# A change to a kernel

A Trainium2 kernel in Tile for eight cores. Each change is traced through the code before it is run; then its result is given, and at the end why.

## The inputs

From the reference program:

~~~python
D_MODEL = 1024
BATCH = 1
SEQ = 2048
DEPTH = 1
CHUNK = 64
LRU_WIDTH = 512
LRU_HEADS = 8
LRU_HEAD_DIM = LRU_WIDTH // LRU_HEADS
LRU_CONV_WIDTH = 4
LRU_C = 8.0
GMLP_WIDTH = 512
GMLP_GROUPS = 4
GMLP_GROUP_DIM = GMLP_WIDTH // GMLP_GROUPS
GMLP_BLOCK = 128
MIX_WIDTH = LRU_WIDTH + GMLP_WIDTH
IN_COLS = 2 * LRU_WIDTH + 2 * GMLP_WIDTH
D_FF = 3 * D_MODEL
FFN_CONV_WIDTH = 3
N_MOD = 6
EPS = 1e-6
kernel_name = "hybrid_rglru_gmlp_convffn_block"
_first_inputs = setup_float32
_narrow_inputs = setup_float32
~~~

The reference program's inputs, by name, type and shape, before any split over the cores:

~~~text
x: bfloat16 [1, 2048, 1024]
c: bfloat16 [1, 1024]
w_ada: bfloat16 [1, 1024, 6144]
b_ada: bfloat16 [1, 6144]
g_mix_pre: bfloat16 [1, 1024]
g_mix_post: bfloat16 [1, 1024]
w_in: bfloat16 [1, 1024, 2048]
conv_w: bfloat16 [1, 4, 512]
conv_b: bfloat16 [1, 512]
w_rgate: bfloat16 [1, 8, 64, 64]
b_rgate: bfloat16 [1, 8, 64]
w_igate: bfloat16 [1, 8, 64, 64]
b_igate: bfloat16 [1, 8, 64]
lru_a: bfloat16 [1, 512]
v_norm_g: bfloat16 [1, 512]
v_norm_b: bfloat16 [1, 512]
w_spatial: bfloat16 [1, 4, 128, 128]
b_spatial: bfloat16 [1, 4, 128]
g_lru_out: bfloat16 [1, 512]
g_gmlp_out: bfloat16 [1, 512]
w_out: bfloat16 [1, 1024, 1024]
g_ffn_pre: bfloat16 [1, 1024]
g_ffn_post: bfloat16 [1, 1024]
w_up: bfloat16 [1, 1024, 6144]
ffn_conv_w: bfloat16 [1, 3, 6144]
ffn_conv_b: bfloat16 [1, 6144]
w_down: bfloat16 [1, 3072, 1024]
~~~

## The kernel

This version passes the check below. Parts that the changes do not touch are left out, as marked.

~~~python
import contextlib
from concourse import bass, mybir
from concourse.libnrt import (
    TRN2_NUM_CORES_PER_NODE,
    PhysicalAddress,
    get_dma_mask_from_physical,
    logical_to_physical_core_id,
)
from concourse.masks import make_identity
AF = mybir.ActivationFunctionType
OP = mybir.AluOpType
F32 = mybir.dt.float32
BF = mybir.dt.bfloat16
AX = mybir.AxisListType
ET = mybir.EngineType
EPS = 1e-6
ALL8 = ("core_a", "core_b", "hbm")
EARLY = 6
def input_shard_spec():
    return {"c": (None, ALL8), "w_ada": (None, ALL8, None)}
def kernel(tc, ins, outs):
    nc = tc.nc
    ins = {k: v[:] for k, v in ins.items()}
    out = outs[0][:][0]
    x = ins["x"][0]
    groups = [list(range(8))]
    w_in, w_out, w_up, w_down = (ins[k][0] for k in ("w_in", "w_out", "w_up", "w_down"))
    w_ada = ins["w_ada"][0]
    sync_dep = mybir.DependencyInfo(mybir.DependencyClass.Sync, mybir.DependencyReason.DATA)
    with (
        tc.sbuf_pool(name="const", bufs=1) as cp,
        tc.sbuf_pool(name="ring", bufs=8) as wp,
        tc.sbuf_pool(name="work", bufs=2) as tp,
        tc.psum_pool(name="ps", bufs=8) as pp,
        contextlib.ExitStack() as stack,
        tc.manual_schedule(engines={ET.PE, ET.Activation, ET.DVE, ET.Pool, ET.SP}),
    ):
        mp = stack.enter_context(tc.sbuf_pool(name="mid", bufs=1))
        def ps(shape=(128, 512), dt=F32):
            return pp.tile(list(shape), dt, tag="ps", name="ps")
        def rows(ap):
            return ap.flatten().rearrange("(r p) -> r p", p=128)
        V, A, P, T = nc.vector, nc.scalar, nc.gpsimd, nc.tensor
        flight = []
        def stream(dst, src, after=None):
            d = nc.sync.dma_start(out=dst, in_=src)
            if len(flight) >= 3:
                tc.add_manual_dep(d.ins, flight[-3], sync_dep, reason="bounded queue")
            if after is not None:
                tc.add_manual_dep(d.ins, after, sync_dep, reason="after a send")
            flight.append(d.ins.name)
        def kmaj(w, c0, after=None, nm="wk"):
            t = wp.tile([128, 8, 512], BF, tag="w", name=nm)
            src = w[:, c0 : c0 + 512].rearrange("(k p) c -> p k c", p=128)
            stream(t[:, 0:4, :], src[:, 0:4, :])
            stream(t[:, 4:8, :], src[:, 4:8, :], after)
            return t
        def rmaj(w, r0, after=None, nm="wr"):
            t = wp.tile([128, 4, 1024], BF, tag="w", name=nm)
            src = w[r0 : r0 + 512, :].rearrange("(k p) c -> p k c", p=128)
            stream(t[:, 0:2, :], src[:, 0:2, :])
            stream(t[:, 2:4, :], src[:, 2:4, :], after)
            return t
        ones = cp.tile([128, 512], BF, name="ones")
# ... lines 65 to 82 stand in the diff
        def rowset(names, eng, nm):
            n = sum(k for _, k in names)
            t = mp.tile([n, 128], BF, name=nm)
            off, pos = {}, 0
            for name, k in names:
                eng.dma_start(out=t[pos : pos + k, :], in_=rows(ins[name]))
                off[name] = pos
                pos += k
            return t, off
        pE, offE = rowset(
            [("b_ada", 48), ("g_mix_pre", 8), ("conv_w", 16), ("conv_b", 4), ("b_rgate", 4), ("b_igate", 4)], P, "pE"
# ... lines 94 to 103 left out
        hall = cp.tile([128, 9, 16], BF, name="hall")
        V.memset(hall[:, 0, :], 0.0)
        wg = []
        for nm in ("w_rgate", "w_igate"):
            t = cp.tile([128, 4, 128], BF, name="bd_" + nm)
            V.memset(t[:], 0.0)
            wg.append(t)
        zeros = mp.tile([128, 256], F32, name="zeros")
        V.memset(zeros[:], 0.0)
        vpid = V.partition_id()
        mask = cp.tile([128, 1], F32, name="mask")
        V.tensor_copy(out=mask[:], in_=mrow[:, bass.ds(vpid, 1)])
        def tiny(nm, n=1, p=128, bufs=2):
            return tp.tile([p, n], F32, tag=nm, name=nm, bufs=bufs)
        def pw(dst, src):
            n = src.shape[-1]
            P.tensor_tensor(out=dst, in0=src, in1=mhalf[: src.shape[0], 0:n], op=OP.pow)
        def keep_busy(n):
            pw_ = ps()
            for _ in range(n):
                T.matmul(pw_[:], lhsT=ones[:, 0:128], rhs=ones[:], start=True, stop=True)
        keep_busy(8)
        cth = cp.tile([128, 1], F32, name="cth")
        A.activation(cth[:], c_t[:], AF.Tanh, scale=0.5)
        chalf = cp.tile([128, 1], F32, name="chalf")
# ... lines 129 to 152 stand in the diff
        s = cp.tile([128, 4], F32, name="s")
        s2 = cp.tile([128, 4], F32, name="s2")
        acc = cp.tile([128, 4], F32, name="acc")
        relu = cp.tile([128, 4], F32, name="relu")
        sp = cp.tile([128, 4], F32, name="sp")
        sp2 = cp.tile([128, 4], F32, name="sp2")
        spm4 = cp.tile([128, 4], F32, name="spm4")
        def softplus():
            yield V.tensor_scalar(out=d[:], in0=e[:], scalar1=2.0, scalar2=None, op0=OP.add)
# ... lines 162 to 165 left out
            for kk in (13, 11, 9, 7, 5, 3):
                yield V.scalar_tensor_tensor(
                    out=acc[:], in0=acc[:], scalar=1.0 / kk, in1=s2[:], op0=OP.add, op1=OP.mult
                )
            yield V.tensor_scalar(
                out=relu[:], in0=la[:], scalar1=-1.0, scalar2=0.0, op0=OP.mult, op1=OP.max
            )
            yield V.scalar_tensor_tensor(out=acc[:], in0=acc[:], scalar=1.0, in1=s[:], op0=OP.add, op1=OP.mult)
            yield V.scalar_tensor_tensor(
                out=sp[:], in0=acc[:], scalar=2.0, in1=relu[:], op0=OP.mult, op1=OP.add
            )
            yield V.tensor_scalar(out=sp2[:], in0=sp[:], scalar1=2.0, scalar2=None, op0=OP.mult)
            yield V.tensor_scalar(out=spm4[:], in0=sp[:], scalar1=-4.0, scalar2=None, op0=OP.mult)
        soft = softplus()
        def step(n):
            for _ in range(n):
                next(soft, None)
        xn = mp.tile([128, 2, 1024], BF, tag="m4b", name="xn")
        scr = tp.tile([128, 1024], BF, tag="scq", name="scq")
# ... lines 185 to 191 stand in the diff
            sa, sb, sc, r = sums[t]
            A.activation(scr[:, 0:512], xb[:, t, 0:512], AF.Square, accum_out=sa[:])
            V.scalar_tensor_tensor(
# ... lines 195 to 216 stand in the diff
        def transp(t):
            for k in range(8):
                T.transpose(bank(k, 4 + t * 128, 132 + t * 128), xn[:, t, k * 128 : (k + 1) * 128], ident[:])
# ... lines 220 to 228 stand in the diff
        step(1)
        V.tensor_tensor(out=sh1[:], in0=sh1[:], in1=colE("b_ada", 0, 16), op=OP.add)
        step(1)
        V.scalar_tensor_tensor(
# ... lines 233 to 259 stand in the diff
        stream(t[:, 0:4, :], src0[:, 0:4, :])
        stream(t[:, 4:8, :], src0[:, 4:8, :], trig0)
        win[0] = t
        for i, nm in enumerate(("w_rgate", "w_igate")):
            wv = ins[nm][0].rearrange("(b two) i j -> two i b j", two=2)
            for h in range(2):
                nc.sync.dma_start(out=wg[i][h * 64 : h * 64 + 64, :, h * 64 : h * 64 + 64], in_=wv[h])
        ada25 = wp.tile([128, 4096], BF, tag="w", name="ada25")
        for h in range(2):
            stream(ada25[:, h * 2048 : h * 2048 + 2048], w_ada[:, 2048 + h * 2048 : 4096 + h * 2048])
        win[3] = kmaj(w_in, 1536, None, "win3")
        win[2] = kmaj(w_in, 1024, None, "win2")
        win[1] = kmaj(w_in, 512, None, "win1")
        wout = {}
        wout[0] = rmaj(w_out, 0, None, "wout0")
        wsp = mp.tile([128, 4, 128], BF, name="wsp")
        P.dma_start(out=wsp[:], in_=ins["w_spatial"][0].rearrange("g i j -> i g j"))
        vnb = mp.tile([128, 512], BF, name="vnb")
        P.dma_start(out=vnb[:], in_=ins["v_norm_b"].broadcast_to([128, 512]))
        bsp = mp.tile([1, 512], BF, name="bsp")
        P.dma_start(out=bsp[:], in_=ins["b_spatial"].rearrange("a g i -> a (g i)"))
        pL, offL = rowset(
            [("g_mix_post", 8), ("g_ffn_pre", 8), ("g_ffn_post", 8), ("g_lru_out", 4), ("g_gmlp_out", 4),
             ("v_norm_g", 4)], P, "pL",
        )
        pb = mp.tile([96, 128], BF, name="pb")
        pc = mp.tile([96, 128], BF, name="pc")
        fcw = rows(ins["ffn_conv_w"])
        P.dma_start(out=pb[:], in_=fcw[0:96, :])
        P.dma_start(out=pc[0:48, :], in_=fcw[96:144, :])
        P.dma_start(out=pc[48:96, :], in_=rows(ins["ffn_conv_b"]))
        av = mp.tile([128, 4, 256], F32, name="av")
        qv = mp.tile([128, 4, 256], F32, name="qv")
        hl = mp.tile([128, 4, 256], F32, name="hl")
        Ac = mp.tile([128, 4, 256], F32, name="Ac")
        carry = cp.tile([128, 2, 4], F32, name="carry")
# ... lines 296 to 302 stand in the diff
                )
        def z_out(b):
            zbs[b] = tp.tile([128, 259], BF, tag="zb", name="zb")
            V.tensor_copy(out=zbs[b][:], in_=pz[b][:])
            V.tensor_scalar(out=zbs[b][:, 0:3], in0=zbs[b][:, 0:3], scalar1=mask[:], scalar2=None, op0=OP.mult)
        def conv_mm(b):
            pxs[b] = ps((128, 256))
            for k in range(4):
                T.matmul(
                    pxs[b][:], lhsT=dconv[:, b, k, :], rhs=zbs[b][:, k : k + 256], start=(k == 0), stop=(k == 3)
                )
        def conv_out(b):
            xcbs[b] = tp.tile([128, 256], BF, tag="xcb", name="xcb", bufs=4)
            V.tensor_scalar(out=xcbs[b][:], in0=pxs[b][:], scalar1=colE("conv_b", b), scalar2=None, op0=OP.add)
        def gates_mm(b):
            pgs[b] = ps((128, 2, 256))
            for i in range(2):
                T.matmul(pgs[b][:, i, :], lhsT=wg[i][:, b, :], rhs=xcbs[b][:], start=True, stop=True)
        def gate_act(b):
            tr = tp.tile([128, 256], F32, tag="tr", name="tr")
            A.activation(tr[:], pgs[b][:, 0, :], AF.Tanh, scale=0.5, bias=hb[:, b : b + 1])
            ti = tp.tile([128, 256], F32, tag="ti", name="ti")
            A.activation(ti[:], pgs[b][:, 1, :], AF.Tanh, scale=0.5, bias=hb[:, 4 + b : 5 + b])
            A.activation(av[:, b, :], tr[:], AF.Exp, scale=spm4[:, b : b + 1], bias=spm4[:, b : b + 1])
            A.activation(qv[:, b, :], tr[:], AF.Tanh, scale=sp2[:, b : b + 1], bias=sp2[:, b : b + 1])
            tis[b] = ti
        def gate_vec(b):
            V.scalar_tensor_tensor(
                out=hl[:, b, :], in0=tis[b][:], scalar=1.0, in1=xcbs[b][:], op0=OP.add, op1=OP.mult
            )
            V.scalar_tensor_tensor(
                out=hl[:, b, :], in0=av[:, b, :], scalar=1.0, in1=hl[:, b, :], op0=OP.add, op1=OP.mult
            )
        def decay_scan(b):
            V.tensor_tensor_scan(
                out=Ac[:, b, :], data0=av[:, b, :], data1=zeros[:], initial=1.0, op0=OP.mult, op1=OP.add
            )
        uT = mp.tile([128, 2, 4, 128], BF, name="uT")
        gT = mp.tile([128, 2, 4, 128], BF, name="gT")
        vn = mp.tile([128, 2, 512], BF, name="vn")
        pv, pu, pg = {}, {}, {}
        def v_mm(t, k0=0, k1=8):
            if k0 == 0:
                pv[t] = ps()
            for k in range(k0, k1):
                T.matmul(
                    pv[t][:], lhsT=hT[:, k, 32 + t * 128 : 160 + t * 128], rhs=win[3][:, k, :],
                    start=(k == 0), stop=(k == 7),
                )
        def c_mm(dst, t, w):
            dst[t] = ps((128, 4, 128))
            for b in range(4):
                for k in range(8):
                    T.matmul(
                        dst[t][:, b, :], lhsT=w[:, k, b * 128 : (b + 1) * 128],
                        rhs=hT[:, k, 32 + t * 128 : 160 + t * 128], start=(k == 0), stop=(k == 7),
                    )
        def colL(name, i=0, n=1):
            return cL[:, offL[name] + i : offL[name] + i + n]
        z_mm(0)
        z_mm(1)
# ... lines 364 to 401 stand in the diff
        wsT = mp.tile([128, 4, 128], BF, name="wsT")
# ... lines 403 to 435 stand in the diff
            A.activation(gv[t][:], pv[t][:], AF.Gelu_apprx_tanh)
            st = tp.tile([128, 6], F32, tag="st", name="st")
            V.bn_stats(out=st[:], in_=gv[t][:])
            mv[t] = tp.tile([128, 2], F32, tag="mv", name="mv")
            V.bn_aggr(out=mv[t][:], in_=st[:])
            ve = tiny("ve")
            V.tensor_scalar(out=ve[:], in0=mv[t][:, 1:2], scalar1=EPS, scalar2=None, op0=OP.add)
            rvs[t] = tiny("rv")
            pw(rvs[t][:], ve[:])
        def v_norm(t):
# ... lines 446 to 462 stand in the diff
            for g in range(4):
                T.matmul(
                    sms[t][:, g, :], lhsT=vn[:, t, g * 128 : (g + 1) * 128], rhs=wsT[:, g, :], start=True, stop=True
                )
        def gmlp(t):
            sm = tp.tile([128, 4, 128], BF, tag="h", name="sm")
            for g in range(4):
                V.scalar_tensor_tensor(
                    out=sm[:, g, :], in0=sms[t][:, g, :], scalar=colL("v_norm_g", g), in1=Tb[:, g, :],
# ... lines 472 to 478 stand in the diff
            for b in range(4):
                V.scalar_tensor_tensor(
                    out=h[:, b, :], in0=Ac[:, b, t * 128 : t * 128 + 128], scalar=hin[:, b : b + 1],
# ... lines 482 to 501 stand in the diff
        def fl(t):
            return t[:].rearrange("p b r -> p (b r)")
# ... lines 504 to 546 stand in the diff
        wo = {}
        def wo_mm(t):
            pss = ps((128, 2))
            banks_ = {}
            for part in range(2):
                for half in range(2):
# ... lines 553 to 559 stand in the diff
                    if half == 0:
                        for b in range(4):
                            T.matmul(
                                pss[:, part : part + 1], lhsT=ysq[:, part * 4 + b, t, :], rhs=ones[:, 0:1],
                                start=(b == 0), stop=(b == 3),
                            )
# ... lines 566 to 572 stand in the diff
                ssy, ry = tiny(f"ssy{part}"), tiny(f"ry{part}")
                V.tensor_scalar(
                    out=ssy[:], in0=pss[:, part : part + 1], scalar1=1.0 / 512, scalar2=EPS, op0=OP.mult, op1=OP.add
                )
                pw(ry[:], ssy[:])
                rys.append(ry)
                if part == 0:
                    for half in range(2):
                        hs = slice(half * 512, (half + 1) * 512)
                        A.activation(yo[:, hs], banks_[0, half][:], AF.Copy, scale=ry[:])
            yield
            for half in range(2):
                hs = slice(half * 512, (half + 1) * 512)
                V.scalar_tensor_tensor(
                    out=yo[:, hs], in0=banks_[1, half][:], scalar=rys[1][:], in1=yo[:, hs], op0=OP.mult, op1=OP.add
                )
# ... lines 589 to 595 stand in the diff
                if half == 0:
                    s1, ro = tiny("s1"), tiny("ro")
                    V.tensor_scalar(
                        out=s1[:], in0=ss[:, 0:1], scalar1=ss[:, 1:2], scalar2=1024 * EPS, op0=OP.add, op1=OP.add
                    )
                    pw(ro[:], s1[:])
            yield
            ss3 = tiny("ss3", 2)
            scq = tp.tile([128, 1024], BF, tag="scq", name="scq")
            for half in range(2):
                hs = slice(half * 512, (half + 1) * 512)
                V.scalar_tensor_tensor(
                    out=x2[:, t, hs], in0=yq[:, hs], scalar=ro[:], in1=xb[:, t, hs], op0=OP.mult, op1=OP.add
                )
                A.activation(scq[:, hs], x2[:, t, hs], AF.Square, accum_out=ss3[:, half : half + 1])
            yield
            s3, r2 = tiny("s3"), tiny("r2")
            V.tensor_scalar(
                out=s3[:], in0=ss3[:, 0:1], scalar1=ss3[:, 1:2], scalar2=1024 * EPS, op0=OP.add, op1=OP.add
            )
            pw(r2[:], s3[:])
# ... lines 617 to 622 left out
            A.activation(xn2[:, t, 512:1024], x2[:, t, 512:1024], AF.Copy, scale=r32[:])
        def h2(t):
            for half in range(2):
                bank_ = ps((128, 4, 128), BF)
                for k in range(4):
                    kk = half * 4 + k
# ... lines 629 to 663 stand in the diff
            m = n - 2
            halves = []
# ... lines 666 to 672 stand in the diff
                    )
                cv = tp.tile([128, 256], F32, tag=f"cv{q}", name="cv")
                A.activation(
                    cv[:, 0:m], pf[:, 2:n], AF.Identity, scale=fcol[:, 96 + fb : 97 + fb],
                    bias=fcol[:, 144 + fb : 145 + fb],
                )
                V.scalar_tensor_tensor(
                    out=cv[:, 0:m], in0=pf[:, 1 : n - 1], scalar=fcol[:, 48 + fb : 49 + fb], in1=cv[:, 0:m],
                    op0=OP.mult, op1=OP.add,
                )
                co = tp.tile([128, 256], BF, tag=f"co{q}", name="co")
                V.scalar_tensor_tensor(
                    out=co[:, 0:m], in0=pf[:, 0:m], scalar=fcol[:, fb : fb + 1], in1=cv[:, 0:m],
                    op0=OP.mult, op1=OP.add,
                )
                halves.append(co)
# ... lines 689 to 695 stand in the diff
        pend = None
        jobs = [(f, 130, 128) for f in range(EARLY)]
        jobs += [(f, 0, 132) for f in range(EARLY)]
        jobs += [(f, 0, 258) for f in range(EARLY, 24)]
        for i, job in enumerate(jobs):
            if i == EARLY:
                h2(0)
                V.tensor_copy(
                    out=h2T[:, :, 30:32],
                    in_=hall[:, bass.ds(vpid, 1), :].rearrange("p r (k c) -> p (r k) c", k=8),
                )
            nxt = ffn(*job)
            if i < EARLY:
                next(n0, None)
# ... lines 710 to 724 stand in the diff
            for c0, n in chunks:
                p_ = ps((128, n))
                for f in range(24):
                    T.matmul(
                        p_[:], lhsT=act[:, f, t * 128 : t * 128 + 128], rhs=wdn[f // 4][:, f % 4, c0 : c0 + n],
                        start=(f == 0), stop=(f == 23),
                    )
                pd.append(p_)
            return pd
        def final(t, pd):
            yo = tp.tile([128, 1024], F32, tag="yo", name="yo")
            ss = tiny("ssf", 3)
            for i, (c0, n) in enumerate(chunks):
                sc_ = tp.tile([128, 512], BF, tag="sc_", name="sc_")
                A.activation(sc_[:, 0:n], pd[i][:], AF.Square, accum_out=ss[:, i : i + 1])
                V.tensor_tensor(out=yo[:, c0 : c0 + n], in0=pd[i][:], in1=G2[:, c0 : c0 + n], op=OP.mult)
                if i == 1:
                    sab = tiny("sab")
                    V.tensor_scalar(
                        out=sab[:], in0=ss[:, 0:1], scalar1=ss[:, 1:2], scalar2=1024 * EPS, op0=OP.add, op1=OP.add
                    )
            s1, ro = tiny("s1"), tiny("ro")
            V.tensor_tensor(out=s1[:], in0=ss[:, 2:3], in1=sab[:], op=OP.add)
            pw(ro[:], s1[:])
            for half in range(2):
                hs = slice(half * 512, (half + 1) * 512)
# ... lines 751 to 785 stand in the diff
~~~

## The check

Each version is built for the chip and then run in the instruction-level simulator with its race detector on. The run must end, and the outputs must be finite and agree with the reference within bounds. A version can fail by a data race, a semaphore race, a deadlock, NaN or inf, wrong values, a read of memory that it has not written, or a refusal by the build. The simulator fills memory that was never written with NaN and refuses most reads of bytes that still belong to an earlier tile. Tile gives a tile its slot at its first write; tiles of one tag take their slots in the order in which the code first writes them, while other ready work may be reordered; a deadlock over slots is found when the kernel is built.

## Change 1, to the kernel above

~~~diff
--- before.py
+++ after.py
@@ -65,18 +65,36 @@
         V.memset(ones[:], 1.0)
         dum = cp.tile([128, 1], F32, name="dum")
         A.activation(dum[:], ones[:, 0:1], AF.Tanh)
+        parts, everys = [], []
+        for i, n in enumerate((16, 32)):
+            parts.append(cp.tile([128, n], F32, name=f"part{i}"))
+            everys.append(cp.tile([128, 8, n], F32, name=f"every{i}"))
+        class Gather:
+            def __init__(self, dst, name):
+                self.dst = dst
+                self.ctx = tc.collective(replica_groups=groups, shared_outs=[dst], sems=1, stream=name)
+                self.cc = self.ctx.__enter__()
+            def send(self, src):
+                cc = self.cc
+                (recv,) = cc.sems
+                inc = cc.remote_dma_broadcast_einops(self.dst, src, remote_sem=recv, repeat="R p f -> S p R f")
+                trig = cc.last_trigger
+                cc.wait_inc(recv, inc, acquire=[self.dst])
+                self.ctx.__exit__(None, None, None)
+                return getattr(trig, "ins", trig).name
+        x_mod0 = Gather(everys[0][:], "mod0")
         c_t = cp.tile([128, 1], BF, name="c_t")
         nc.sync.dma_start(out=c_t[:], in_=ins["c"].rearrange("a p -> p a"))
         ada01 = mp.tile([128, 2048], BF, tag="m4a", name="ada01")
         for h in range(2):
             nc.sync.dma_start(out=ada01[:, h * 1024 : h * 1024 + 1024], in_=w_ada[:, h * 1024 : h * 1024 + 1024])
-        apid = A.partition_id()
+        la = cp.tile([128, 4], BF, name="la")
         xb = cp.tile([128, 2, 1024], BF, name="xb")
         xh = mp.tile([4, 1024], BF, name="xh")
-        A.dma_start(out=xh[:], in_=x[bass.ds((apid * 256 + 2044) % 2048, 4), :])
+        spid = nc.sync.partition_id()
+        nc.sync.dma_start(out=xh[:], in_=x[bass.ds((spid * 256 + 2044) % 2048, 4), :])
         for t in (1, 0):
-            A.dma_start(out=xb[:, t, :], in_=x[bass.ds(apid * 256 + t * 128, 128), :])
-        la = cp.tile([128, 4], BF, name="la")
+            nc.sync.dma_start(out=xb[:, t, :], in_=x[bass.ds(spid * 256 + t * 128, 128), :])
         nc.sync.dma_start(out=la[:], in_=ins["lru_a"][0].rearrange("(b p) -> p b", p=128))
         ident = cp.tile([128, 128], BF, name="ident")
         make_identity(nc, ident[:])
@@ -129,24 +147,14 @@
         V.tensor_scalar(out=chalf[:], in0=c_t[:], scalar1=0.5, scalar2=None, op0=OP.mult)
         cact = cp.tile([128, 1], BF, name="cact")
         V.scalar_tensor_tensor(out=cact[:], in0=cth[:], scalar=1.0, in1=chalf[:], op0=OP.add, op1=OP.mult)
-        parts, everys = [], []
-        for i, n in enumerate((16, 32)):
-            parts.append(cp.tile([128, n], F32, name=f"part{i}"))
-            everys.append(cp.tile([128, 8, n], F32, name=f"every{i}"))
         def mod_mm(pm, src, b0, b1):
             for b in range(b0, b1):
                 T.matmul(pm[:, b : b + 1], lhsT=src[:, b * 128 : (b + 1) * 128], rhs=cact[:], start=True, stop=True)
-        def allgather(dst, src, stream_):
-            with tc.collective(replica_groups=groups, shared_outs=[dst], sems=1, stream=stream_) as cc:
-                (recv,) = cc.sems
-                inc = cc.remote_dma_broadcast_einops(dst, src, remote_sem=recv, repeat="R p f -> S p R f")
-                trig = cc.last_trigger
-                cc.wait_inc(recv, inc, acquire=[dst])
-            return getattr(trig, "ins", trig).name
         pm0 = ps((128, 16))
         mod_mm(pm0, ada01, 0, 16)
         V.tensor_copy(out=parts[0][:], in_=pm0[:, 0:16])
-        trig0 = allgather(everys[0][:], parts[0][:], "mod0")
+        trig0 = x_mod0.send(parts[0][:])
+        x_mod1 = Gather(everys[1][:], "mod1")
         ab = cp.tile([128, 4], F32, name="ab")
         e = cp.tile([128, 4], F32, name="e")
         d = cp.tile([128, 4], F32, name="d")
@@ -185,7 +193,7 @@
         xhs = mp.tile([4, 1024], BF, name="xhs")
         sah, sch, rh = tiny("sah"), tiny("sch"), tiny("rh")
         A.activation(xhs[:], xh[:], AF.Square, accum_out=sah[0:4])
-        keep_busy(5)
+        keep_busy(6)
         rx = {}
         sums = {t: (tiny("sa"), tiny("sb"), tiny("sc"), tiny("r")) for t in (1, 0)}
         for t in (1, 0):
@@ -195,22 +203,25 @@
                 out=scr[:, 512:1024], in0=xb[:, t, 512:1024], scalar=1.0, in1=xb[:, t, 512:1024],
                 op0=OP.mult, op1=OP.mult, accum_out=sb[:],
             )
-            V.tensor_scalar(out=sc[:], in0=sb[:], scalar1=sa[:], scalar2=1024 * EPS, op0=OP.add, op1=OP.add)
-            pw(r[:], sc[:])
-            rx[t] = r
             if t == 1:
                 V.tensor_scalar(out=sch[0:4], in0=sah[0:4], scalar1=1024 * EPS, scalar2=None, op0=OP.add)
                 pw(rh[0:4], sch[0:4])
                 A.activation(ab[:], la[:], AF.Abs)
-        A.activation(e[:], ab[:], AF.Exp, scale=-1.0)
+                A.activation(e[:], ab[:], AF.Exp, scale=-1.0)
+            V.tensor_scalar(out=sc[:], in0=sb[:], scalar1=sa[:], scalar2=1024 * EPS, op0=OP.add, op1=OP.add)
+            pw(r[:], sc[:])
+            rx[t] = r
+        step(4)
+        V.tensor_scalar(out=xn[:, 1, :], in0=xb[:, 1, :], scalar1=rx[1][:], scalar2=32.0, op0=OP.mult, op1=OP.mult)
+        V.tensor_scalar(out=xhs[:], in0=xh[:], scalar1=rh[0:4], scalar2=32.0, op0=OP.mult, op1=OP.mult)
         cE = cp.tile([128, 84], F32, name="cE")
         ptE = ps((128, 84), BF)
         T.transpose(ptE[:], pE[:], ident[0:84, 0:84])
+        step(1)
         V.tensor_copy(out=cE[:], in_=ptE[:])
+        step(1)
         def colE(name, i=0, n=1):
             return cE[:, offE[name] + i : offE[name] + i + n]
-        V.tensor_scalar(out=xn[:, 1, :], in0=xb[:, 1, :], scalar1=rx[1][:], scalar2=32.0, op0=OP.mult, op1=OP.mult)
-        V.tensor_scalar(out=xhs[:], in0=xh[:], scalar1=rh[0:4], scalar2=32.0, op0=OP.mult, op1=OP.mult)
         banks = [ps((128, 3, 260), BF) for _ in range(3)]
         def bank(k, lo, hi):
             return banks[k // 3][:, k % 3, lo:hi]
@@ -220,9 +231,14 @@
         transp(1)
         for k in range(8):
             T.transpose(bank(k, 0, 4), xhs[:, k * 128 : (k + 1) * 128], ident[0:4, 0:4])
-        keep_busy(2)
         V.tensor_scalar(out=xn[:, 0, :], in0=xb[:, 0, :], scalar1=rx[0][:], scalar2=32.0, op0=OP.mult, op1=OP.mult)
         transp(0)
+        step(2)
+        dconv = mp.tile([128, 4, 4, 128], BF, name="dconv")
+        def diag(b):
+            for k in range(4):
+                A.activation(dconv[:, b, k, :], ident[:], AF.Copy, scale=colE("conv_w", 4 * k + b))
+        diag(0)
         S1 = cp.tile([128, 8], F32, name="S1")
         sh1 = cp.tile([128, 16], F32, name="sh1")
         V.tensor_reduce(out=sh1[:], in_=everys[0][:].rearrange("p r f -> p f r"), axis=AX.X, op=OP.add)
@@ -233,27 +249,20 @@
             out=S1[:], in0=sh1[:, 8:16], scalar=1.0, in1=colE("g_mix_pre", 0, 8), op0=OP.add, op1=OP.mult
         )
         hT = mp.tile([128, 8, 288], BF, name="hT")
-        def modulate(dst, src, k, S, sh):
-            if k % 2 == 0:
+        def modulate(eng, dst, src, k, S, sh):
+            if eng is V:
                 V.tensor_scalar(
                     out=dst, in0=src, scalar1=S[:, k : k + 1], scalar2=sh[:, k : k + 1], op0=OP.mult, op1=OP.add
                 )
             else:
                 A.activation(dst, src, AF.Identity, scale=S[:, k : k + 1], bias=sh[:, k : k + 1])
-        for k in range(8):
-            modulate(hT[:, k, 28:288], bank(k, 0, 260), k, S1, sh1)
+        KORD = (0, 3, 1, 4, 2, 5, 6, 7)
+        for k in KORD:
+            modulate(A if k // 3 == 1 else V, hT[:, k, 28:288], bank(k, 0, 260), k, S1, sh1)
+            step(k // 3 != 1)
         hb = cp.tile([128, 8], F32, name="hb")
         V.tensor_scalar(out=hb[:], in0=colE("b_rgate", 0, 8), scalar1=0.5, scalar2=None, op0=OP.mult)
-        cwb = cp.tile([128, 16], BF, name="cwb")
-        V.tensor_copy(out=cwb[:], in_=colE("conv_w", 0, 16))
-        dconv = mp.tile([128, 4, 4, 128], BF, name="dconv")
-        def diag(b):
-            V.tensor_tensor(
-                out=dconv[:, b], in0=ident[:].unsqueeze(1).broadcast_to([128, 4, 128]),
-                in1=cwb[:].rearrange("p (k b) -> p b k", b=4)[:, b].unsqueeze(2).broadcast_to([128, 4, 128]),
-                op=OP.mult,
-            )
-        diag(0)
+        diag(1)
         win = {}
         t = wp.tile([128, 8, 512], BF, tag="w", name="win0")
         src0 = w_in[:, 0:512].rearrange("(k p) c -> p k c", p=128)
@@ -296,7 +305,7 @@
         pz, zbs, pxs, xcbs, pgs, tis = {}, {}, {}, {}, {}, {}
         def z_mm(b):
             pz[b] = ps((128, 259))
-            for k in range(8):
+            for k in KORD:
                 T.matmul(
                     pz[b][:], lhsT=win[0][:, k, b * 128 : (b + 1) * 128], rhs=hT[:, k, 29:288],
                     start=(k == 0), stop=(k == 7),
@@ -364,38 +373,41 @@
         z_out(0)
         step(2)
         conv_mm(0)
+        diag(2)
         z_mm(2)
         conv_out(0)
         z_out(1)
-        diag(1)
+        step(2)
         gates_mm(0)
         conv_mm(1)
-        step(12)
+        diag(3)
+        step(20)
         gate_act(0)
         z_mm(3)
         conv_out(1)
         z_out(2)
-        diag(2)
         gates_mm(1)
         conv_mm(2)
-        gate_vec(0)
         gate_act(1)
         conv_out(2)
+        gate_vec(0)
         z_out(3)
-        diag(3)
         pm1 = ps((128, 32))
         mod_mm(pm1, ada25, 0, 16)
         gates_mm(2)
         conv_mm(3)
-        decay_scan(0)
+        conv_out(3)
         gate_vec(1)
-        conv_out(3)
         gate_act(2)
         mod_mm(pm1, ada25, 16, 32)
         gates_mm(3)
         gate_act(3)
         V.tensor_copy(out=parts[1][:], in_=pm1[:, 0:32])
-        allgather(everys[1][:], parts[1][:], "mod1")
+        x_mod1.send(parts[1][:])
+        call = cp.tile([128, 8, 8], F32, name="call")
+        x_carry = Gather(call[:], "carry")
+        decay_scan(0)
+        gate_vec(2)
         cL = cp.tile([128, 36], F32, name="cL")
         ptL = ps((128, 36), BF)
         T.transpose(ptL[:], pL[:], ident[0:36, 0:36])
@@ -403,33 +415,71 @@
         ptW = ps((128, 4, 128), BF)
         for g in range(4):
             T.transpose(ptW[:, g, :], wsp[:, g, :], ident[:])
-        decay_scan(1)
-        gate_vec(2)
         V.tensor_copy(out=cL[:], in_=ptL[:])
         V.tensor_copy(out=wsT[:], in_=ptW[:])
         V.memset(wsT[64:128, :, 0:64], 0.0)
         v_mm(1)
+        fcol = cp.tile([128, 192], F32, name="fcol")
+        pt = ps((128, 192), BF)
+        T.transpose(pt[:, 0:96], pb[:], ident[0:96, 0:96])
+        T.transpose(pt[:, 96:192], pc[:], ident[0:96, 0:96])
+        decay_scan(1)
         decay_scan(2)
         gate_vec(3)
         decay_scan(3)
+        V.tensor_copy(out=carry[:, 0, :], in_=Ac[:, :, 255])
+        md = cp.tile([128, 32], F32, name="md")
+        V.tensor_reduce(out=md[:], in_=everys[1][:].rearrange("p r f -> p f r"), axis=AX.X, op=OP.add)
         Tb = mp.tile([128, 4, 128], F32, name="Tb")
         pT = ps((128, 4, 128))
         for g in range(4):
             T.matmul(pT[:, g, :], lhsT=vnb[:, g * 128 : (g + 1) * 128], rhs=wsT[:, g, :], start=True, stop=False)
             T.matmul(pT[:, g, :], lhsT=ones[0:1, 0:128], rhs=bsp[:, g * 128 : (g + 1) * 128], start=False, stop=True)
-        V.tensor_copy(out=Tb[:], in_=pT[:])
-        V.tensor_copy(out=carry[:, 0, :], in_=Ac[:, :, 255])
+        V.tensor_tensor(out=md[:], in0=md[:], in1=colE("b_ada", 16, 32), op=OP.add)
+        S2 = cp.tile([128, 8], F32, name="S2")
+        V.scalar_tensor_tensor(
+            out=S2[:], in0=md[:, 16:24], scalar=1.0, in1=colL("g_ffn_pre", 0, 8), op0=OP.add, op1=OP.mult
+        )
+        sh2 = md[:, 8:16]
+        gcs = {}
+        for nm, lo in (("g_mix_post", 0), ("g_ffn_post", 24)):
+            gcs[nm] = cp.tile([128, 8], BF, name="gc" + nm)
+            V.scalar_tensor_tensor(
+                out=gcs[nm][:], in0=md[:, lo : lo + 8], scalar=32.0, in1=colL(nm, 0, 8), op0=OP.mult, op1=OP.mult
+            )
+        def gate_rows(nm):
+            G = cp.tile([128, 1024], BF, name="G" + nm)
+            for half in range(2):
+                pG = ps()
+                for k in range(4):
+                    kk = half * 4 + k
+                    T.matmul(
+                        pG[:, k * 128 : (k + 1) * 128], lhsT=gcs[nm][:, kk : kk + 1].broadcast_to([128, 128]),
+                        rhs=ident[:], start=True, stop=True,
+                    )
+                A.copy(G[:, half * 512 : (half + 1) * 512], pG[:])
+            return G
         c_mm(pu, 1, win[2])
-        c_mm(pg, 1, win[1])
         for b in range(0, 4, 2):
             A.activation(qv[:, b : b + 2, :], qv[:, b : b + 2, :], AF.Sqrt, scale=0.25)
-        for b in range(4):
+        def bx(b):
             V.tensor_tensor(out=hl[:, b, :], in0=hl[:, b, :], in1=qv[:, b, :], op=OP.mult)
+        def state_scan(b):
             V.tensor_tensor_scan(
                 out=hl[:, b, :], data0=av[:, b, :], data1=hl[:, b, :], initial=0.0, op0=OP.mult, op1=OP.add
             )
+        bx(0)
+        bx(1)
+        state_scan(0)
+        bx(2)
+        state_scan(1)
+        bx(3)
+        state_scan(2)
+        state_scan(3)
         V.tensor_copy(out=carry[:, 1, :], in_=hl[:, :, 255])
-        call = cp.tile([128, 8, 8], F32, name="call")
+        A.copy(Tb[:], pT[:])
+        A.copy(fcol[:], pt[:])
+        c_mm(pg, 1, win[1])
         gv, mv, rvs = {}, {}, {}
         def v_stats(t):
             gv[t] = tp.tile([128, 512], F32, tag="gv", name="gv")
@@ -446,17 +496,9 @@
             V.tensor_scalar(
                 out=vn[:, t, :], in0=gv[t][:], scalar1=mv[t][:, 0:1], scalar2=rvs[t][:], op0=OP.subtract, op1=OP.mult
             )
-        ug, gg = {}, {}
         yb = mp.tile([128, 8, 2, 128], BF, tag="m4b", name="yb")
-        yg = mp.tile([128, 8, 2, 128], BF, name="yg")
         ysq = mp.tile([128, 8, 2, 128], BF, tag="m4a", name="ysq")
         hin = cp.tile([128, 4], F32, name="hin")
-        def g_scale(dst, src, t, name, nm):
-            dst[t] = tp.tile([128, 4, 128], BF, tag=nm, name=nm, bufs=1)
-            for b in range(4):
-                V.tensor_scalar(
-                    out=dst[t][:, b, :], in0=src[:, t, b, :], scalar1=colL(name, b), scalar2=None, op0=OP.mult
-                )
         sms = {}
         def gmlp_mm(t):
             sms[t] = ps((128, 4, 128))
@@ -472,7 +514,6 @@
                     op0=OP.mult, op1=OP.add,
                 )
             V.tensor_tensor(out=yb[:, 4:8, t, :], in0=sm[:], in1=uT[:, t], op=OP.mult)
-            V.tensor_tensor(out=yg[:, 4:8, t, :], in0=sm[:], in1=ug[t][:], op=OP.mult)
             A.activation(ysq[:, 4:8, t, :], yb[:, 4:8, t, :], AF.Square)
         def lru_out(t):
             h = tp.tile([128, 4, 128], BF, tag="h", name="h")
@@ -482,20 +523,29 @@
                     in1=hl[:, b, t * 128 : t * 128 + 128], op0=OP.mult, op1=OP.add,
                 )
             V.tensor_tensor(out=yb[:, 0:4, t, :], in0=h[:], in1=gT[:, t], op=OP.mult)
-            V.tensor_tensor(out=yg[:, 0:4, t, :], in0=h[:], in1=gg[t][:], op=OP.mult)
             A.activation(ysq[:, 0:4, t, :], yb[:, 0:4, t, :], AF.Square)
-        trigc = allgather(call[:], carry[:].rearrange("p a b -> p (a b)"), "carry")
+        trigc = x_carry.send(carry[:].rearrange("p a b -> p (a b)"))
+        hall_ = Gather(hall[:, 1:9, :], "halo")
         wout[1] = rmaj(w_out, 512, trigc, "wout1")
         wup = {}
         for j in range(6):
             for q in range(2):
                 wup[j, q] = kmaj(w_up, q * 3072 + j * 512, None, "wup")
         wdn = [rmaj(w_down, j * 512, None, "wdn") for j in range(6)]
+        def row_scale(eng, part, b):
+            g = colL(("g_lru_out", "g_gmlp_out")[part], b)
+            if eng is V:
+                V.tensor_scalar(out=wout[part][:, b, :], in0=wout[part][:, b, :], scalar1=g, scalar2=None, op0=OP.mult)
+            else:
+                A.activation(wout[part][:, b, :], wout[part][:, b, :], AF.Copy, scale=g)
         v_stats(1)
+        row_scale(A, 0, 0)
+        row_scale(A, 0, 1)
         A.activation(gT[:, 1], pg[1][:], AF.Gelu_apprx_tanh)
         A.activation(uT[:, 1], pu[1][:], AF.Gelu_apprx_tanh)
-        g_scale(gg, gT, 1, "g_lru_out", "gg")
-        v_norm(1)
+        G1 = gate_rows("g_mix_post")
+        row_scale(V, 0, 2)
+        row_scale(V, 0, 3)
         cS = cp.tile([128, 4, 9], F32, name="cS")
         V.tensor_copy(out=cA[:, :, 1:9], in_=call[:, :, 0:4].rearrange("p r b -> p b r"))
         V.tensor_copy(out=cH[:, :, 1:9], in_=call[:, :, 4:8].rearrange("p r b -> p b r"))
@@ -504,43 +554,17 @@
         V.tensor_tensor_scan(out=fl(cS), data0=fl(cA), data1=fl(cH), initial=0.0, op0=OP.mult, op1=OP.add)
         V.tensor_copy(out=hin[:].unsqueeze(2), in_=cS[:, :, bass.ds(vpid, 1)])
         v_mm(0)
+        lru_out(1)
+        v_norm(1)
+        row_scale(V, 1, 0)
+        row_scale(V, 1, 1)
+        row_scale(A, 1, 2)
+        row_scale(A, 1, 3)
+        c_mm(pu, 0, win[2])
         gmlp_mm(1)
-        lru_out(1)
-        g_scale(ug, uT, 1, "g_gmlp_out", "ug")
         gmlp(1)
-        c_mm(pu, 0, win[2])
         v_stats(0)
         A.activation(uT[:, 0], pu[0][:], AF.Gelu_apprx_tanh)
-        md = cp.tile([128, 32], F32, name="md")
-        V.tensor_reduce(out=md[:], in_=everys[1][:].rearrange("p r f -> p f r"), axis=AX.X, op=OP.add)
-        V.tensor_tensor(out=md[:], in0=md[:], in1=colE("b_ada", 16, 32), op=OP.add)
-        S2 = cp.tile([128, 8], F32, name="S2")
-        V.scalar_tensor_tensor(
-            out=S2[:], in0=md[:, 16:24], scalar=1.0, in1=colL("g_ffn_pre", 0, 8), op0=OP.add, op1=OP.mult
-        )
-        sh2 = md[:, 8:16]
-        def gate_cols(nm, lo):
-            gc = cp.tile([128, 8], F32, name="gc" + nm)
-            V.tensor_tensor(out=gc[:], in0=md[:, lo : lo + 8], in1=colL(nm, 0, 8), op=OP.mult)
-            dgs = []
-            for k in range(8):
-                dg = tp.tile([128, 128], BF, tag="dg", name="dg", bufs=8)
-                V.tensor_scalar(
-                    out=dg[:], in0=ident[:], scalar1=gc[:, k : k + 1], scalar2=32.0, op0=OP.mult, op1=OP.mult
-                )
-                dgs.append(dg)
-            return dgs
-        def gate_rows(nm, dgs):
-            G = cp.tile([128, 1024], BF, name="G" + nm)
-            for half in range(2):
-                pG = ps()
-                for k in range(4):
-                    T.matmul(
-                        pG[:, k * 128 : (k + 1) * 128], lhsT=ones[:, 0:128], rhs=dgs[half * 4 + k][:],
-                        start=True, stop=True,
-                    )
-                A.copy(G[:, half * 512 : (half + 1) * 512], pG[:])
-            return G
         x2 = cp.tile([128, 2, 1024], F32, name="x2")
         xn2 = cp.tile([128, 2, 1024], BF, name="xn2")
         h2T = cp.tile([128, 8, 288], BF, name="h2T")
@@ -553,7 +577,7 @@
                     p_ = ps()
                     for b in range(4):
                         T.matmul(
-                            p_[:], lhsT=yg[:, part * 4 + b, t, :],
+                            p_[:], lhsT=yb[:, part * 4 + b, t, :],
                             rhs=wout[part][:, b, half * 512 : half * 512 + 512], start=(b == 0), stop=(b == 3),
                         )
                     banks_[part, half] = p_
@@ -566,7 +590,7 @@
             wo[t] = (pss, banks_)
         def wo_norm(t, G):
             pss, banks_ = wo[t]
-            yo = tp.tile([128, 1024], F32, tag="yo", name="yo")
+            yo = tp.tile([128, 1024], BF, tag="yob", name="yo")
             ss = tiny("ss", 2)
             rys = []
             for part in range(2):
@@ -589,7 +613,7 @@
                 sc_ = tp.tile([128, 512], BF, tag="sc_", name="sc_")
                 A.activation(sc_[:], yo[:, hs], AF.Square, accum_out=ss[:, half : half + 1])
             yield
-            yq = tp.tile([128, 1024], F32, tag="yq", name="yq", bufs=1)
+            yq = tp.tile([128, 1024], BF, tag="yq", name="yq")
             for half in range(2):
                 hs = slice(half * 512, (half + 1) * 512)
                 V.tensor_tensor(out=yq[:, hs], in0=yo[:, hs], in1=G[:, hs], op=OP.mult)
@@ -629,35 +653,26 @@
                     T.transpose(bank_[:, k, :], xn2[:, t, kk * 128 : (kk + 1) * 128], ident[:])
                 for k in range(4):
                     kk = half * 4 + k
-                    modulate(h2T[:, kk, 32 + t * 128 : 160 + t * 128], bank_[:, k, :], kk, S2, sh2)
+                    modulate((V, A)[half], h2T[:, kk, 32 + t * 128 : 160 + t * 128], bank_[:, k, :], kk, S2, sh2)
         wo_mm(1)
-        dg1 = gate_cols("g_mix_post", 0)
-        v_norm(0)
-        gmlp_mm(0)
-        G1 = gate_rows("g_mix_post", dg1)
-        g_scale(ug, uT, 0, "g_gmlp_out", "ug")
         n1 = wo_norm(1, G1)
         next(n1)
         c_mm(pg, 0, win[1])
+        v_norm(0)
+        gmlp_mm(0)
+        next(n1)
+        A.activation(gT[:, 0], pg[0][:], AF.Gelu_apprx_tanh)
         gmlp(0)
         next(n1)
-        A.activation(gT[:, 0], pg[0][:], AF.Gelu_apprx_tanh)
-        next(n1)
-        g_scale(gg, gT, 0, "g_lru_out", "gg")
         lru_out(0)
         next(n1)
         wo_mm(0)
         next(n1)
-        fcol = cp.tile([128, 192], F32, name="fcol")
-        pt = ps((128, 192), BF)
-        T.transpose(pt[:, 0:96], pb[:], ident[0:96, 0:96])
-        T.transpose(pt[:, 96:192], pc[:], ident[0:96, 0:96])
-        V.tensor_copy(out=fcol[:], in_=pt[:])
         next(n1, None)
         h2(1)
         hs_ = cp.tile([128, 8, 2], BF, name="hs_")
         V.tensor_copy(out=hs_[:], in_=h2T[:, :, 286:288])
-        allgather(hall[:, 1:9, :], hs_[:].rearrange("p a b -> p (a b)"), "halo")
+        hall_.send(hs_[:].rearrange("p a b -> p (a b)"))
         n0 = wo_norm(0, G1)
         act = cp.tile([128, 24, 256], BF, name="act")
         def ffn(f, c0, n):
@@ -666,7 +681,7 @@
             for q in range(2):
                 fb = q * 24 + f
                 pf = ps((128, n))
-                for k in range(8):
+                for k in (0, 4, 1, 5, 2, 6, 3, 7):
                     T.matmul(
                         pf[:], lhsT=wup[f // 4, q][:, k, (f % 4) * 128 : (f % 4 + 1) * 128],
                         rhs=h2T[:, k, 30 + c0 : 30 + c0 + n], start=(k == 0), stop=(k == 7),
@@ -689,7 +704,7 @@
             def finish():
                 ge = tp.tile([128, 256], BF, tag="ge", name="ge")
                 A.activation(ge[:, 0:m], halves[0][:, 0:m], AF.Gelu_apprx_tanh)
-                V.tensor_tensor(
+                (P if n > 132 else V).tensor_tensor(
                     out=act[:, f, c0 : c0 + m], in0=ge[:, 0:m], in1=halves[1][:, 0:m], op=OP.mult
                 )
             return finish
@@ -710,15 +725,16 @@
             if pend:
                 pend()
             pend = nxt
-            if i == EARLY + 12:
-                dg2 = gate_cols("g_ffn_post", 24)
-            if i == EARLY + 15:
-                G2 = gate_rows("g_ffn_post", dg2)
+            if i == EARLY + 4:
+                stack.close()
+                lp = stack.enter_context(tc.sbuf_pool(name="late", bufs=1, reuse_waits="tile"))
+                gats = [
+                    [lp.tile([128, n_, 1024], BF, name=f"gat{t}_{k}") for k, n_ in enumerate((3, 1, 1, 1, 1))]
+                    for t in range(2)
+                ]
+                fo = lp.tile([128, 2, 1024], BF, name="fo")
+                G2 = gate_rows("g_ffn_post")
         pend()
-        stack.close()
-        lp = stack.enter_context(tc.sbuf_pool(name="late", bufs=1, reuse_waits="tile"))
-        gat = lp.tile([128, 7, 2, 1024], BF, name="gat")
-        fo = lp.tile([128, 2, 1024], BF, name="fo")
         chunks = [(0, 512), (512, 256), (768, 256)]
         def down(t):
             pd = []
@@ -751,35 +767,40 @@
                 V.scalar_tensor_tensor(
                     out=fo[:, t, hs], in0=yo[:, hs], scalar=ro[:], in1=x2[:, t, hs], op0=OP.mult, op1=OP.add
                 )
-        def gather(t):
+        def open_gather(t):
+            ctx = tc.collective(
+                replica_groups=groups, shared_outs=[g_[:] for g_ in gats[t]], sems=5, stream=f"gather{t}"
+            )
+            return ctx, ctx.__enter__()
+        def gather(t, ctx, cc):
             ov = out.rearrange("(r t p) d -> t p r d", r=8, p=128)[t]
-            with tc.collective(
-                replica_groups=groups, shared_outs=[gat[:, :, t, :]], sems=5, stream=f"gather{t}"
-            ) as cc:
-                for arm in tc.SwitchCoreId([ET.Pool, ET.SP], n=512):
-                    rank = arm.logical % 8
-                    if rank == 0:
-                        nc.sync.dma_start(out=ov[:, 0, :], in_=fo[:, t, :])
-                        cc.wait_entry_barrier(synchronizes=[gat[:, :, t, :]])
-                        cc.wait_inc(cc.sems[0], 3 * 8, acquire=[gat[:, 0:3, t, :]])
-                        for i in range(4):
-                            cc.wait_inc(cc.sems[1 + i], 8, acquire=[gat[:, 3 + i, t, :]])
-                        nc.sync.dma_start(out=ov[:, 1:4, :], in_=gat[:, 0:3, t, :])
-                        for i in range(4):
-                            nc.sync.dma_start(out=ov[:, 4 + i, :], in_=gat[:, 3 + i, t, :])
-                    else:
-                        phys0 = logical_to_physical_core_id(
-                            (arm.logical - rank) % TRN2_NUM_CORES_PER_NODE, arm.node_id_4, trn_type="TRN2"
-                        )
-                        mask_ = get_dma_mask_from_physical(arm.pa.phys, phys0)
-                        eng = [e_ for e_ in range(16) if mask_ >> e_ & 1]
-                        assert len(eng) >= 8
-                        pa0 = PhysicalAddress.from_phys(phys0, node_id=arm.node_id_4)
-                        cc.remote_dma(
-                            gat[:, rank - 1, t, :], fo[:, t, :], remote_sem=cc.sems[max(0, rank - 3)], pid=pa0.pnc,
-                            routing_id=pa0.rid, dma_engine_mask=sum(1 << e_ for e_ in eng[:8]),
-                        )
+            for arm in tc.SwitchCoreId([ET.Pool, ET.SP], n=512):
+                rank = arm.logical % 8
+                if rank == 0:
+                    nc.sync.dma_start(out=ov[:, 0, :], in_=fo[:, t, :])
+                    cc.wait_entry_barrier(synchronizes=[g_[:] for g_ in gats[t]])
+                    r0 = 1
+                    for i, g_ in enumerate(gats[t]):
+                        n_ = 3 if i == 0 else 1
+                        cc.wait_inc(cc.sems[i], 8 * n_, acquire=[g_[:]])
+                        nc.sync.dma_start(out=ov[:, r0 : r0 + n_, :], in_=g_[:])
+                        r0 += n_
+                else:
+                    phys0 = logical_to_physical_core_id(
+                        (arm.logical - rank) % TRN2_NUM_CORES_PER_NODE, arm.node_id_4, trn_type="TRN2"
+                    )
+                    mask_ = get_dma_mask_from_physical(arm.pa.phys, phys0)
+                    eng = [e_ for e_ in range(16) if mask_ >> e_ & 1]
+                    assert len(eng) >= 8
+                    pa0 = PhysicalAddress.from_phys(phys0, node_id=arm.node_id_4)
+                    i = max(0, rank - 3)
+                    cc.remote_dma(
+                        gats[t][i][:, rank - 1 if i == 0 else 0, :], fo[:, t, :], remote_sem=cc.sems[i],
+                        pid=pa0.pnc, routing_id=pa0.rid, dma_engine_mask=sum(1 << e_ for e_ in eng[:8]),
+                    )
+            ctx.__exit__(None, None, None)
         for t in range(2):
+            opened = open_gather(t)
             pd = down(t)
             final(t, pd)
-            gather(t)
+            gather(t, *opened)
~~~

### Trace

1. The hunks in order.
 - H1: `parts`/`everys` move up; a `Gather` class splits opening a collective from sending; the `x` loads move from the ACT queue to SP with `spid`; `la` is declared earlier.
 - H2: `allgather` becomes `x_mod0.send`; `x_mod1` is opened.
 - H3: `keep_busy(6)`; `e` moves into `t == 1`; softplus steps, `xn` and `xhs` are reordered; a `keep_busy(2)` goes; `diag` moves to ACT.
 - H4: `modulate` takes an engine; `KORD`; `cwb` is dropped.
 - H5: `z_mm` uses `KORD`; the gate phase is reordered; `x_carry` opens early; `md`, `gcs`, `fcol`, `Tb` and the scans move.
 - H6: `yg`, `ug` and `gg` go, and `wout` is scaled in place.
 - H7: `yo`/`yq` become bf16; `h2` splits engines by half; `hall_` opens early.
 - H8: `ffn` contraction order; a Pool multiply; `stack.close()` moves to `i == EARLY + 4`; `gat` becomes ten tiles; the gather opens before `down`.

2. Does the new contraction order break PSUM accumulation? `KORD = (0, 3, 1, 4, 2, 5, 6, 7)` with `start=(k == 0), stop=(k == 7)`: trip one is k=0, the middle trips carry no start, and the last is k=7. The `ffn` order `(0, 4, 1, 5, 2, 6, 3, 7)` also begins with 0 and ends with 7. Each k occurs once, so the start flag still leads its group.

3. Can ACT and DVE meet in one PSUM bank? The Trainium skill's PSUM page says two engines on one bank and quadrant collide. `A if k // 3 == 1 else V` gives k=0,1,2 (bank tile 0) and 6,7 (tile 2) to V, and 3,4,5 (tile 1) to A. In `h2`, `(V, A)[half]` follows `bank_`, allocated once per half. One reader engine per bank; Tile orders each behind the transposes.

4. Is softplus finished before `gate_act(0)`? `e` is written in trip `t == 1`, before `step(4)`. `la`, read by `ab`, is loaded on SP earlier in the code. `step(k // 3 != 1)` gives `range(True)`, one step, for five of the eight k. Steps total 4+1+1+2+1+1+5+2+2+20 = 39, against 1+1+2+2+12 or so before, where the printed earlier calls already exhausted the generator. `spm4` and `sp2` therefore precede their readers.

5. Is `dconv` right? Before, `"p (k b) -> p b k"` picked column 4k+b; now `colE("conv_w", 4 * k + b)` does. `cE` is copied before `diag(0)`. Each `diag(b)` precedes `conv_mm(b)`: 0 and 1 before the z phase, 2 after `conv_mm(0)`, 3 after `conv_mm(1)`. The `[128,1]` fp32 scale is an operand ACT takes.

6. Could the two-slot tags of the gate phase lock? `ti`: act(0), act(1), vec(0), vec(1), act(2), act(3), vec(2), vec(3). At act(2) the slot of 0 is free; at act(3) the slot of 1 is, since `gate_vec(1)` precedes `gate_act(2)`. `zb`: `z_out(2)` follows `conv_mm(0)`, and `z_out(3)` follows `conv_mm(1)`. `xcb` has four slots for four tiles. No write waits for a later read.

7. PSUM slots, eight of them. After `v_mm(1)`: pv1, pt, pT, pu1 are four live; `A.copy(Tb)` and `A.copy(fcol)` precede pg1, leaving three. Later come pv0, pu0, sms1, then `wo_mm(1)` with pss plus four, then pg0 and sms0 after the first `next(n1)` has released part 0. The peak stays under eight.

8. Does `md` read in time, and is its cross-core wait satisfiable? `everys[1]` is acquired by `cc.wait_inc(recv, inc, acquire=[self.dst])` inside `x_mod1.send`. Every core's `parts[1]` copy precedes that send and needs nothing from `md`. `cL` is copied before `S2`. Contexts never nest: mod0 exits before mod1 opens, mod1 before carry, carry before halo. The early-opened destinations `call` and `hall[:, 1:9, :]` have no other local writer; the memset touches `hall[:, 0, :]` only.

9. Gate rows: `lhsT=gcs[nm][:, kk : kk + 1].broadcast_to([128, 128])`, `rhs=ident`. Out[m, n] = Σp gc[p]·I[p,n] = gc[n], the same row on every partition as ones times a diagonal gave. Both operands are bf16, and the factor 32 sits in `gcs`. Each 128-column group starts and stops alone, so a later start clearing the bank's bits loses no sum.

10. Scaling `wout` rows: `rmaj` puts row r0+b·128+p at `[p, b, :]`, and `colL(name, b)` holds gain b·128+p. All eight (part, b) pairs occur: part 0 A,A,V,V; part 1 V,V,A,A, once each and before `wo_mm(1)`. The input and output of each are the same bytes, not a shifted overlap. `ysq` was already taken from the unscaled `yb`, so the norm is unchanged. bf16 rounding of the weights replaces that of `yg`, an error of like size.

11. Scans: `bx(b)` precedes `state_scan(b)` for 0 to 3; both pairs of `qv` square roots precede. `Ac[:, :, 255]` is copied after `decay_scan(3)`. `lru_out(1)` reads `gT[:, 1]`, `hin` and `hl`, all written above it. `yb` shares `m4b` with `xn`, whose last read is `transp(0)`; `ysq` shares `m4a` with `ada01`, last read for `pm0`.

12. Pool multiply in `finish`: `ge`, `halves[1]` and `act` are SBUF, so the rule that GpSimd cannot touch PSUM is kept. `co1` and `ge` have two slots; finish(f) follows ffn(f+1), before a third `co` is needed.

13. Early `stack.close()` at i=10: what in `mid` is read later? Among others the rest uses `h2T`, `act`, `fcol`, `wup`, `wdn`, `G2`, `gcs`, `ident`, `x2`, all in const or ring, and tiles of the work pool. `hT`, `yb`, `pb`, `dconv` had their last uses before the loop, and `n0` reads `wo_mm(0)` banks. `reuse_waits="tile"` orders late writes after old accesses. Space: `yg` (4 KiB), `ug`/`gg` and `dg` leave, `yob` adds 4 KiB; `gats` plus `fo` equal the old `gat` plus `fo`. No growth.

14. Final gather: `i = max(0, rank - 3)`; ranks 1,2,3 use sem 0 and columns 0..2, with 24 increments awaited; rank 4 uses sem 1, tile 1; rank 7 uses sem 4. The output offsets are r0 = 1, 4, 5, 6, 7. Each tile is wholly received before its DMA, and senders are held by the entry barrier. `gather(0)` exits before `open_gather(1)`.

15. SP loads: `spid` comes from `nc.sync` and is used on `nc.sync`. Whether left-out lines 94 to 103 use `apid` cannot be seen; no printed line does.

16. Weighing: no fault stands. The riskiest new access is the remote write into `gats`, lying over old `mid` bytes with an early-opened context. It is closed by `reuse_waits="tile"`, by the entry barrier that holds the senders, and by every printed `mid` reader ending before the close. The remaining doubt is the builder's handling of a long-open context. The forecast is a pass.

Verdict before the run: it passes the check (chance of passing: 80 in 100).

### Result

The version passed the check.

## Why change 1 passed

A near version read memory that it had not written, or went out of bounds:

~~~text
concourse.bass_interp.WorkerFailure: Worker process crashed during simulation: 1 (exit code 1), 2 (exit code 1), 3 (exit code 1), 4 (exit code 1), 5 (exit code 1), 6 (exit code 1), 7 (exit code 1)
Worker 1 raised RuntimeError: Attempt to read data for sbuf tensor spm4_216 (id: 40) accessed memory that's uninitialized
(The other workers' errors are in this exception's `raised`, and on stderr.)
~~~

From that version to this one:

~~~diff
--- before.py
+++ after.py
@@ -212,4 +212,5 @@
             pw(r[:], sc[:])
             rx[t] = r
+        step(4)
         V.tensor_scalar(out=xn[:, 1, :], in0=xb[:, 1, :], scalar1=rx[1][:], scalar2=32.0, op0=OP.mult, op1=OP.mult)
         V.tensor_scalar(out=xhs[:], in0=xh[:], scalar1=rh[0:4], scalar2=32.0, op0=OP.mult, op1=OP.mult)
@@ -217,5 +218,7 @@
         ptE = ps((128, 84), BF)
         T.transpose(ptE[:], pE[:], ident[0:84, 0:84])
+        step(1)
         V.tensor_copy(out=cE[:], in_=ptE[:])
+        step(1)
         def colE(name, i=0, n=1):
             return cE[:, offE[name] + i : offE[name] + i + n]
@@ -257,4 +260,5 @@
         for k in KORD:
             modulate(A if k // 3 == 1 else V, hT[:, k, 28:288], bank(k, 0, 260), k, S1, sh1)
+            step(k // 3 != 1)
         hb = cp.tile([128, 8], F32, name="hb")
         V.tensor_scalar(out=hb[:], in0=colE("b_rgate", 0, 8), scalar1=0.5, scalar2=None, op0=OP.mult)
@@ -378,11 +382,9 @@
         conv_mm(1)
         diag(3)
-        step(4)
+        step(20)
         gate_act(0)
         z_mm(3)
         conv_out(1)
-        step(1)
         z_out(2)
-        step(20)
         gates_mm(1)
         conv_mm(2)
~~~

The easiest break is `gate_act(0)`, which reads `spm4` and `sp2` as scale and bias. Both are the last results of the lazy generator `softplus()`; each `step` call emits only some of its instructions. The printed calls before `gate_act(0)` ask for 4+1+1+2+1+1+5+2+2+20 = 39 yields. Twelve yields are printed (one `d`, six in the loop, five after it) and four lines are left out, so even one yield per line makes 16. The 19 asked for before `step(20)` already cover that; `step(20)` drains whatever could be left. Surplus calls are harmless, because `next(soft, None)` accepts an exhausted generator.

The near version asked for only 2+1+1+2+2+4 = 12 by that point and put its own `step(20)` after `z_out(2)`, behind `gate_act(0)`. Twelve are too few, since the left-out lines must also write `s`, `s2` and `acc`, and `spm4` is the final yield. The message says `spm4_216` was read while uninitialized; its only printed reader is the `AF.Exp` activation in `gate_act`, which has it as scale and bias, and `gate_act(0)` is the only call of it before that `step(20)`. The deciding rule comes from the code, with the message confirming it: a value from a generator exists only once enough `next` calls have been traced before its reader.

On a chip. No chip run of this version is shown, and a pass in the simulator leaves that open.

The trace in hindsight. The forecast was right. Step 4 decided it, and its sum of 39 recounts correctly. Its comparison is false: "1+1+2+2+12 or so before". The earlier kernel's printed calls give 1+1+2+12 = 16; the second `step(2)`, after `z_out(1)`, is an added line. The generator's length rests on left-out lines, but the first kernel passed with those 16 calls before `gate_act(0)`, so it has at most 16 yields. Step 13 leaves out `mhalf`, which `pw` still reads in `final`; its allocation is not printed, so that closure rested on a guess. The pass settles for this check that doubt, the `apid` doubt of step 15, and step 16's doubt about the contexts held open and the `gats` tiles. Step 16 named `gats` as riskiest; the near version broke at `spm4`.

To carry over. When instructions of a lazy generator are spread through a reordered kernel, add up the `next` calls before the first reader of its last result and compare that sum with the number of yields.
